# A change to a kernel

A Trainium2 kernel in raw Bass. Each change is traced through the code before it is run; then its result is given, and at the end why.

## The inputs

From the reference program:

~~~python
D_MODEL = 1024
BATCH = 1
SEQ = 512
DEPTH = 2
DEC_BATCH = 8
DEC_SEQ = 1
PAST_LEN = 2048
PAGE_SIZE = 128
MIX_WIDTH = D_MODEL
HEAD_DIM = 64
NSA_WIDTH = MIX_WIDTH // 2
NSA_HEADS = NSA_WIDTH // HEAD_DIM
NSA_KV_HEADS = 2
HEADS_PER_KV = NSA_HEADS // NSA_KV_HEADS
KV_WIDTH = NSA_KV_HEADS * HEAD_DIM
N_BRANCH = 3
CMP_STRIDE = 16
CMP_BLOCK = 2 * CMP_STRIDE
CMP_HIDDEN = HEAD_DIM
SEL_BLOCK = 64
SEL_TOPN = 16
WINDOW = 512
ROPE_THETA = 500000.0
ROPE_DIM = HEAD_DIM // 4
Q_BLOCK = 64
RWKV_WIDTH = MIX_WIDTH - NSA_WIDTH
RWKV_HEAD = 64
RWKV_HEADS = RWKV_WIDTH // RWKV_HEAD
DECAY_LORA = 64
AAA_LORA = 64
GATE_LORA = 128
NSA_PROJ = NSA_WIDTH + 6 * KV_WIDTH + N_BRANCH * NSA_HEADS
RWKV_PROJ = 3 * RWKV_WIDTH + DECAY_LORA + AAA_LORA + GATE_LORA
IN_PROJ = NSA_PROJ + RWKV_PROJ
D_FF = 2816
CONV_WIDTH = 3
NORM_EPS = 1e-6
LNX_EPS = 64e-5
NEG = -1e30
FORCED_SCORE = 1e9
kernel_name = "hybrid_nsa_rwkv7_convffn_step"
~~~

The reference program's inputs, by name, type and shape:

~~~text
x_prompt: float32 [1, 512, 1024]
x_sample: float32 [8, 1, 1024]
cache_kv: float32 [2, 160, 128, 4, 2, 64]
page_table: int32 [8, 16]
state_win: float32 [2, 8, 512, 2, 2, 64]
state_wkv: float32 [2, 8, 8, 64, 64]
state_shift: float32 [2, 8, 1792]
state_conv: float32 [2, 8, 2, 2816]
norm_mix_pre: float32 [2, 1024]
norm_mix_post: float32 [2, 1024]
norm_ffn_pre: float32 [2, 1024]
norm_ffn_post: float32 [2, 1024]
w_in: float32 [2, 1024, 3096]
w_out: float32 [2, 1024, 1024]
cmp_pe: float32 [2, 2, 32, 64]
cmp_w1: float32 [2, 2, 32, 64, 64]
cmp_w2: float32 [2, 2, 64, 64]
rwkv_mu: float32 [2, 1792]
rwkv_w0: float32 [2, 512]
rwkv_w_up: float32 [2, 64, 512]
rwkv_a0: float32 [2, 512]
rwkv_a_up: float32 [2, 64, 512]
rwkv_g_up: float32 [2, 128, 512]
rwkv_k_k: float32 [2, 512]
rwkv_k_a: float32 [2, 512]
rwkv_r_k: float32 [2, 8, 64]
rwkv_lnx_w: float32 [2, 512]
rwkv_lnx_b: float32 [2, 512]
ffn_w_up: float32 [2, 1024, 5632]
ffn_conv_w: float32 [2, 3, 2816]
ffn_conv_b: float32 [2, 2816]
ffn_w_down: float32 [2, 2816, 1024]
~~~

## The kernel

This version passes the check below. Parts that the changes do not touch are left out, as marked.

~~~python
from contextlib import ExitStack
import math
import numpy as np
import concourse.bass as bass
from concourse import mybir
F32 = mybir.dt.float32
F32R = mybir.dt.float32r
I32 = mybir.dt.int32
ALU = mybir.AluOpType
ACT = mybir.ActivationFunctionType
AX = mybir.AxisListType.X
P = 128
D_MODEL, SEQ, DEPTH, DEC, PAST, PAGE = 1024, 512, 2, 8, 2048, 128
HD, HEADS, GROUPS = 64, 8, 2
# ... lines 15 to 21 left out
STRIDE, BLOCK = 16, 32
# ... lines 23 to 27 left out
ROPE, THETA = HD // 4, 500000.0
RW = 512
RJ = RW // P
RP = 3 * RJ + 2
# ... lines 32 to 34 left out
CH = 64
SC = 128
# ... lines 37 to 39 left out
QR = 32
QD = DEC // 2
USLOT = 3
# ... lines 43 to 49 left out
RING = 3
# ... lines 51 to 59 left out
LEVELS = 6
# ... lines 61 to 68 left out
def constants():
    c = np.zeros((P, NCONST), np.float32)
    def put(name, a):
        lo, hi = CONST[name]
        c[:a.shape[0], lo:hi] = a
# ... lines 74 to 80 left out
    half = ROPE // 2
# ... lines 82 to 87 left out
    inv = np.float32(THETA) ** (-np.arange(half, dtype=np.float32) / np.float32(half))
# ... lines 89 to 91 left out
    for g in range(GROUPS):
        for k in range(2):
            r = slice(g * HD + k * half, g * HD + (k + 1) * half)
# ... lines 95 to 97 left out
    lev = [(s64 // (2 << i) == t64 // (2 << i)) & (s64 // (1 << i) % 2 == 0) & (t64 // (1 << i) % 2 == 1)
           for i in range(LEVELS)]
# ... lines 100 to 102 left out
    end = np.arange(NCP) * STRIDE + BLOCK - 1
    put("cmask", np.where(end[None, None, :] <= q[:, :, None], 0.0, NEG).reshape(P, -1))
    c0, s0 = np.arange(NCS) * STRIDE, np.arange(NSEL) * SELB
# ... lines 106 to 108 left out
    put("rep", (p[:, None] % QR == p[None, :] % QR).astype(np.float32))
    cur = PAST // SELB
    forced = np.isin(np.arange(NSEL), [0, cur, cur - 1]).astype(np.float32)
# ... lines 112 to 124 stand in the diff
        def put(name, engine, us, *after):
            out.append((("rwkv", sc, name), engine, us, [a if a[0] == "rwkv" else ("rwkv", sc, a[0]) for a in after]))
        put("mix", "DVE", 0.5, *([("rwkv", sc - 1, "out")] if sc else []))
# ... lines 128 to 169 stand in the diff
        put("vrec", "DVE", 4.2, ("var",))
        put("vroot", "ACT", 1.9, ("vrec",))
        put("out", "DVE", 3.8, ("vroot",))
    return out
def att_thread():
    out = []
    for t in range(NQ):
        w = t + 1
        def put(n, name, engine, us, *after):
            out.append((("att", n, name), engine, us, [("att",) + a for a in after]))
        first, last = HEADS * t, HEADS * (t + 1) - 1
        put(t, "cs", "PE", 1.4, *([(first - 1, "evac")] if t else []))
        if t:
            put(first - 1, "values", "PE", 0.2 + 0.35 * t, (first - 1, "evac"))
        put(t, "cmask", "DVE", 1.8, (t, "cs"))
        if t:
            put(t - 1, "heads", "DVE", 0.8, (first - 1, "values"))
        put(t, "cexp", "ACT", 0.6, (t, "cmask"))
        put(t, "cweigh", "DVE", 1.6, (t, "cexp"))
        put(t, "cturn", "PE", 1.2, (t, "cweigh"))
        put(t, "cdone", "DVE", 1.5, (t, "cturn"))
        for u in range(first, last + 1):
            put(u, "scores", "PE", 0.3 + 0.25 * w, (u - 1, "evac") if u > first else (t, "cdone"))
            if u > first:
                put(u - 1, "values", "PE", 0.2 + 0.35 * w, (u - 1, "evac"))
            put(u, "mask", "DVE", 0.8 + 0.25 * w, (u, "scores"))
            put(u, "exp", "ACT", 1.0 + 0.22 * w, (u, "mask"))
            put(u, "weigh", "DVE", 0.9 + 0.25 * w, (u, "exp"))
            put(u, "turn", "PE", 0.1 + 0.36 * w, (u, "weigh"))
            put(u, "evac", "ACT", 0.3 + 0.22 * w, (u, "turn"))
    put(last, "values", "PE", 0.2 + 0.35 * w, (last, "evac"))
    put(NQ - 1, "heads", "DVE", 0.8, (last, "values"))
    return out
def sample_thread():
    out = []
    def put(name, n, engine, us, *after):
# ... lines 206 to 213 stand in the diff
    for name, engine, us in (("c_scores", "PE", 1.5), ("c_max", "DVE", 0.4), ("c_exp", "ACT", 0.6), ("c_weigh", "DVE", 1.0),
                             ("c_same", "PE", 0.8), ("c_impt", "DVE", 0.8), ("c_imp", "PE", 4.2), ("c_top", "DVE", 4.0)):
        put(name, 0, engine, us)
    for h in range(2):
        put("win_new", h, "DVE", 0.3, U_WK + h)
        put("win_k", h, "PE", 1.5, U_WK + h)
    for kind in ("win", "sel"):
        if kind == "sel":
            for h in range(2):
                for b in range(QD):
                    put("sel_k", QD * h + b, "PE", 0.7, U_SK + QD * h + b)
                put("sel_bias", h, "DVE", 0.8)
            put("sel_new", 0, "PE", 0.6)
        for name, engine, us in (("_max", "DVE", 0.6), ("_max_t", "PE", 0.3), ("_max_r", "DVE", 0.7), ("_max_b", "PE", 0.2),
                                 ("_nm", "DVE", 0.3), ("_exp", "ACT", 1.4), ("_den", "PE", 0.2), ("_rr", "DVE", 1.4)):
            put(kind + name, 0, engine, us)
# ... lines 230 to 238 left out
        for h in range(2):
            if kind == "win":
                put("win_v", h, "PE", 1.8, U_WV + h)
            else:
                for b in range(QD):
                    put("sel_v", QD * h + b, "PE", 0.6, U_SV + QD * h + b)
            put(kind + "_vo", h, "ACT", 0.8)
            put(kind + "_out", h, "PE", 1.2)
            put(kind + "_add", h, "DVE", 0.3)
    put("smp_done", 0, "DVE", 0.5)
    return out
def load_thread(smp):
    last_use = {}
    for key, _, _, after in smp:
        for a in after:
            if a[0] == "load":
                last_use[a[1]] = key
    return [(("load", u, "unit"), "SP", 0.6 * UNIT_DMAS[u] + 0.5, [last_use[u - USLOT]] if u >= USLOT else [])
            for u in range(N_UNIT)]
def merged_order():
# ... lines 259 to 264 stand in the diff
            if at[i] == len(thread):
                continue
            key, engine, us, after = thread[at[i]]
# ... lines 268 to 280 stand in the diff
def count(names):
    return {n: i + 1 for i, n in enumerate(names.split())}
MM_AT = count("c_scores c_same c_imp win_max_t win_max_b win_den win_turn win_out0 win_out1 "
# ... lines 284 to 292 left out
class Order:
    def __init__(self, eng, sem):
        self.eng, self.sem, self.n = eng, sem, 0
    def go(self, ins):
        self.n += 1
        ins.then_inc(self.sem, 1)
    def settle(self):
        self.eng.wait_ge(self.sem, self.n)
    def do(self, ins):
        self.go(ins)
        self.settle()
    def tell(self, sem):
        self.settle()
        self.eng.sem_inc(sem, 1)
def build(nc, I, O):
    with ExitStack() as ctx:
# ... lines 309 to 324 left out
        state = sb("state", [P, RJ, CH])
# ... lines 326 to 333 left out
        arena = sb("arena", [P, ARENA])
# ... lines 335 to 360 left out
        lora = at(2 * RW)
        work0 = where[0]
        xs = at(RP, SC)
        dif = at(RP, SC)
        zz = at(2, RJ, CH, reset=where[0] - RP * SC)
# ... lines 366 to 368 left out
        siggl = at(SC)
        gg = at(RJ, SC)
        kk = at(RJ, SC)
        t0 = at(RJ, SC)
# ... lines 373 to 377 left out
        aa = at(RJ, SC)
        cum = at(RJ, SC)
        pex = at(RJ, SC)
        km = at(RJ, SC)
        piv = at(RJ, SC)
        gb = at(2, RJ, 2, CH, reset=dead)
        gk = at(2, RJ, 2, CH)
        btm = at(2, RJ, CH)
        ktm = at(2, RJ, CH)
        vtm = at(2, RJ, CH)
        ar = at(RJ, 2, 2, CH)
# ... lines 389 to 392 left out
        uu = at(RJ, CH)
# ... lines 394 to 438 left out
        smp = nc.alloc_sbuf_tensor_at("smp", [P, RING * KB * P], F32, offset=ring_base)
# ... lines 440 to 461 left out
        ps = ctx.enter_context(nc.psum_tensor("ps", [P, 8, 512], F32))
# ... lines 463 to 467 left out
        S = {n: ctx.enter_context(nc.semaphore(n)) for n in names}
        T = {n: ctx.enter_context(nc.semaphore("rwkv_" + n)) for n in PER_SC}
        w_ready = [ctx.enter_context(nc.semaphore(f"w_ready{i}")) for i in range(RING)]
        c_ready = [ctx.enter_context(nc.semaphore(f"c_ready{i}")) for i in range(USLOT)]
        go = {e: ctx.enter_context(nc.semaphore(f"go_{e}")) for e in ("pe", "v", "a", "p")}
# ... lines 473 to 479 left out
        def C(name, i=None):
            lo, hi = COLS[name]
            return par[:, lo:hi] if i is None else par[:, lo + i:lo + i + 1]
        ident, blk = K("ident"), K("blk")
        eye = K("eye")
        def wide(col, n):
            return col.unsqueeze(2).to_broadcast((P, col.shape[1], n))
# ... lines 487 to 490 left out
        def b4(i, n=SC):
            return ps[:, i, 0:RJ * n].rearrange("p (j n) -> p j n", j=RJ)
# ... lines 493 to 511 left out
        def unit_landed(eng, u):
            eng.wait_ge(c_ready[u % USLOT], 16 * sum(UNIT_DMAS[u % USLOT:u + 1:USLOT]))
            return slots[u % USLOT]
        def load_unit(eng, kind, l, u):
            slot, done = slots[u % USLOT], c_ready[u % USLOT]
            if u >= USLOT:
                eng.wait_ge(S["u_used"], u - USLOT + 1)
            if U_WK <= u < U_SK:
                src = I["kwin"] if u < U_WV else I["vwin"]
                h = (u - U_WK) % 2
                eng.dma_start(slot.rearrange("p (b n) -> p b n", b=QD),
                              src[l, QD * h:QD * (h + 1)].rearrange("b p n -> p b n")).then_inc(done, 16)
# ... lines 524 to 529 left out
            _, regs = nc.values_load_multi_w_load_instructions(
                pages[0:1, first:first + n], engines=[kind], min_val=0, max_val=N_POOL - 1)
            for i, r in enumerate(regs):
                eng.dma_start(dst[:, i, :], src[l * N_POOL + r]).then_inc(done, 16)
        @block.sync
        def _(sp):
# ... lines 536 to 550 left out
            with sp.Fori(0, DEPTH) as l:
                sp.dma_start(par[:], I["cols"][l]).then_inc(S["params"], 16)
                sp.dma_start(prev_s, I["shift"][l].rearrange("p (a b) -> p a b", a=RP)).then_inc(S["params"], 16)
                sp.dma_start(lora, I["lora"][l]).then_inc(S["params"], 16)
# ... lines 555 to 562 left out
                for c in range(2):
                    for g in range(GROUPS):
                        sp.dma_start(pe_c[g * HD:(g + 1) * HD, c, :], I["pe"][l, c]).then_inc(S["w1_ready"], 16)
# ... lines 566 to 569 left out
                sp.dma_start(smp[:, 0:2048], I["w1_pairs"][l]).then_inc(S["w1s_ready"], 16)
                sp.dma_start(smp[:, 2048:2304], I["w2_pairs"][l]).then_inc(S["w1s_ready"], 16)
# ... lines 572 to 591 left out
                sp.dma_start(O["wkv_p"][l].rearrange("p (a b) -> p a b", a=RJ), state[:]).then_inc(S["stores"], 16)
# ... lines 593 to 606 left out
        def _(pe):
# ... lines 608 to 650 left out
            with pe.Fori(0, DEPTH) as _l:
# ... lines 652 to 695 left out
                pe.wait_ge(S["vt_ev"], 1)
                def lora_products(n, ready, done):
                    pe.wait_ge(*ready)
# ... lines 699 to 710 stand in the diff
                mmul(ps[:, 3, 0:RJ * DEC], blk, t1[:, :, 0:DEC], start=True, stop=True)
                for part in range(2):
                    for j in range(RJ):
                        for b in range(DEC):
                            for h in range(2):
                                r = slice(h * HD, (h + 1) * HD)
                                if part == 0:
                                    last = mmul(ps[r, 4 + j, b * CH:(b + 1) * CH],
                                                pex[r, j, b:b + 1].to_broadcast((HD, HD)), ss[r, j, b, :], start=True, stop=True)
                                else:
                                    last = mmul(ps[r, 4 + j, b * CH:(b + 1) * CH],
                                                xs[r, 2 * RJ + j, b:b + 1].to_broadcast((HD, HD)), eye[r, :], start=True, stop=True)
                    last.then_inc(S["rs_mm"], 1)
                    pe.wait_ge(S["rs_prep"], 2 + part)
# ... lines 725 to 735 left out
                HP = [slice(h * HD, (h + 1) * HD) for h in range(2)]
                def rwkv(sc, stage):
                    at_sc = lambda name, n: (T[name], PER_SC[name] * sc + n)
                    if stage == "lora":
                        lora_products(SC, at_sc("act1", 1), T["lora1"])
                    elif stage == "kknorm":
                        pe.wait_ge(*at_sc("x1", 2))
                        mmul(ps[:, 3, :], blk, t0, start=True, stop=True).then_inc(T["kk1"], 1)
                    elif stage[0] == "pairs":
                        pe.wait_ge(*at_sc("prep", 2))
# ... lines 746 to 752 left out
                    elif stage == "nmm":
                        pe.wait_ge(*at_sc("gmask", 1))
# ... lines 755 to 758 left out
                        last.then_inc(T["nmm"], 1)
                    elif stage[0] == "tm":
                        n, src = ((1, bt), (2, kt), (3, xs[:, 2 * RJ:3 * RJ, :]))[stage[1]]
                        if n == 2:
                            pe.wait_ge(*at_sc("gmask", 2))
# ... lines 764 to 768 left out
                    elif stage[0] == "inv":
                        lv = stage[1]
                        pe.wait_ge(*at_sc("inv_z", lv))
                        pe.wait_ge(*at_sc("mm_ok", lv))
                        for cj in range(2 * RJ):
                            c, j = divmod(cj, RJ)
                            for r in HP:
                                last = mmul(ps[r, 0, cj * CH:(cj + 1) * CH], mm[r, lv % 2, cj, :], ww[r, c, j, :], start=True, stop=True)
                        last.then_inc(T["inv_q"], 1)
                    elif stage[0] == "dbl":
                        lv = stage[1]
                        if lv == 1:
                            pe.wait_ge(*at_sc("tm_ev", 3))
                        pe.wait_ge(*at_sc("inv_qc", lv))
                        for cj in range(2 * RJ):
                            c, j = divmod(cj, RJ)
                            for r in HP:
                                last = mmul(ps[r, 1, cj * CH:(cj + 1) * CH], qq[r, c, j, :], zz[r, c, j, :], start=True, stop=True)
# ... lines 787 to 793 stand in the diff
                        pe.wait_ge(*at_sc("inv_z", LEVELS))
                        if sc or c:
                            pe.wait_ge(T["s_ok"], 2 * sc + c)
                        for j in range(RJ):
                            for r in HP:
                                o = ps[r, 0, j * CH:(j + 1) * CH]
# ... lines 800 to 805 stand in the diff
                        for j in range(RJ):
                            for r in HP:
                                last = mmul(ps[r, 1, j * CH:(j + 1) * CH], zz[r, c, j, :], rh[r, j, :], start=True, stop=True)
                        last.then_inc(T["u_mm"], 1)
                    elif stage[0] == "advance":
                        c = stage[1]
# ... lines 812 to 825 stand in the diff
                    elif stage == "var":
                        pe.wait_ge(*at_sc("yc", 1))
                        mmul(ps[:, 1, :], onesblk[:], t0, start=True, stop=True).then_inc(T["var_mm"], 1)
                def att(n, step):
                    t, i, br = UNITS[n]
                    rows = [slice(g * HD, (g + 1) * HD) for g in range(GROUPS)]
# ... lines 832 to 859 left out
                    elif step == "values":
# ... lines 861 to 868 left out
                            for g, r in enumerate(rows):
                                last = mmul(ps[r, 7, cols], vt[:, br, k, r], ppt[:, g, k * P:(k + 1) * P], start=False, stop=(br == 1 and k == t))
# ... lines 871 to 886 stand in the diff
                        mmul(W[:, 0:NCS], w2s[:, 0, :], hid[:, 0, 0:NCS], start=True, stop=True)
                        mmul(W[0:NCS, 2 * P:3 * P], hid[:, 1, 0:NCS], w2s[:, 1, :], start=True, stop=True).then_inc(S["cmp_o"], 1)
# ... lines 889 to 958 left out
                    elif step == "sel_v":
                        b, half = n % QD, n // QD
# ... lines 961 to 996 left out
        def _(act):
# ... lines 998 to 1000 left out
            with act.Fori(0, DEPTH) as l:
# ... lines 1002 to 1010 left out
                def evac(dst):
                    n = n_dense[0]
                    act.wait_ge(S["w_used"], tile_done(n))
                    A(dst, ps[:, 2 * (n % 3), 0:HALF], ACT.Copy).then_inc(S["evac_a"], 1)
                    n_dense[0] += 1
                def split_w(*chunks):
                    for n in chunks:
                        if n != C_GATE and n < N_CHUNK:
# ... lines 1019 to 1021 left out
                            A(ring_hi[:, n % RING_HI, :], ring[:, n % RING, :], ACT.Copy).then_inc(S["w_hi"], 1)
                def split_s(dst, src, k):
                    A(dst[:, k, :], src[:, k, :], ACT.Copy).then_inc(S["s_hi"], 1)
# ... lines 1025 to 1055 left out
                for br in range(2):
                    o.go(A(vt[:, br, :, :].rearrange("p t n -> p (t n)"), ps[:, 6 + br, :], ACT.Copy))
                o.tell(S["vt_ev"])
                act.wait_ge(S["cmpp_mm"], 1)
                o.go(A(rows_p[0:NCP + 1, :, :], ps[0:NCP + 1, 3, 0:2 * P].rearrange("p (c n) -> p c n", c=2), ACT.Copy))
                o.tell(S["gelu_p"])
                act.wait_ge(S["cmpp_mm"], 2)
                o.do(A(cb[:], ps[:, 2, NCP:2 * NCP + 2:NCP + 1], ACT.Copy))
# ... lines 1064 to 1067 left out
                o.go(A(kcp, ps[:, 4, 0:NCP], ACT.Copy))
                o.go(A(vcp[0:NCP, :], ps[0:NCP, 5, 0:P], ACT.Copy))
                o.tell(S["kcp_ok"])
                act.wait_ge(S["params"], 48)
                act.wait_ge(S["rs_x"], 1)
# ... lines 1073 to 1079 stand in the diff
                    o.go(A(gg[:, j, 0:DEC], ps[:, 2, j * DEC:(j + 1) * DEC], ACT.Copy))
                act.wait_ge(S["rs_mm"], 1)
                o.go(A(t1[:, :, 0:DEC], b4(3, DEC), ACT.Sqrt))
                o.settle()
# ... lines 1084 to 1089 left out
                wide_copy = lambda dst, b, n=2 * RJ * CH: o.go(A(dst, ps[:, b, 0:n], ACT.Copy))
                def rwkv(sc, stage):
                    at_sc = lambda name, n: (T[name], PER_SC[name] * sc + n)
                    if stage == "tanh":
                        act.wait_ge(*at_sc("x1", 1))
# ... lines 1095 to 1108 stand in the diff
                        o.tell(T["root1"])
                    elif stage == "exps":
                        act.wait_ge(*at_sc("ld_ok", 1))
# ... lines 1112 to 1114 left out
                        o.tell(T["exp1"])
                    elif stage[0] == "tmcopy":
                        n = stage[1]
                        act.wait_ge(*at_sc("tm_mm", n + 1))
                        wide_copy((btm, ktm, vtm)[n].rearrange("p c j t -> p (c j t)"), n + 1)
                        o.tell(T["tm_ev"])
                    elif stage[0] == "qcopy":
                        act.wait_ge(*at_sc("inv_q", stage[1]))
                        wide_copy(qq.rearrange("p c j t -> p (c j t)"), 0)
                        o.tell(T["inv_qc"])
                    elif stage[0] == "rhcopy":
                        act.wait_ge(*at_sc("rh_mm", stage[1] + 1))
                        wide_copy(rh.rearrange("p j t -> p (j t)"), 0, RJ * CH)
                        o.tell(T["rh_ev"])
                    elif stage[0] == "ucopy":
                        act.wait_ge(*at_sc("u_mm", stage[1] + 1))
# ... lines 1131 to 1137 stand in the diff
                        act.wait_ge(*at_sc("var_v", 1))
                        o.go(A(t1, t1, ACT.Sqrt))
                        o.tell(T["var_a"])
                def att(n, step):
# ... lines 1142 to 1239 left out
        def _(pool):
# ... lines 1241 to 1246 left out
            with pool.Fori(0, DEPTH) as _l:
# ... lines 1248 to 1251 left out
                for sc in range(SEQ // SC):
                    for lv in range(1, LEVELS):
                        if lv == 1:
                            pool.wait_ge(T["gmask"], 2 * sc + 2)
                        if lv > 2:
                            pool.wait_ge(T["inv_q"], (LEVELS - 1) * sc + lv - 2)
# ... lines 1258 to 1278 left out
        def _(dve):
            o = Order(dve, S["v_own"])
            v = nc.vector
            MUL, ADD, SUB, MAX = ALU.mult, ALU.add, ALU.subtract, ALU.max
# ... lines 1283 to 1285 left out
            with dve.Fori(0, DEPTH) as _l:
                dve.sem_clear(S["v_own"])
# ... lines 1288 to 1319 left out
                for k in range(KB):
                    v.scalar_tensor_tensor(hm[:, k, :], x[:, k, :], C("mix_pre", k), rs, MUL, MUL).then_inc(S["norm_h"], 1)
                split_s(hm_lo, hm, hm_hi, KB)
                o.go(v.memset(pr[:, :, 0:1], 0.0))
                o.go(v.memset(state[:], 0.0))
# ... lines 1325 to 1328 left out
                def mix(q, n, cur, prev, prepared=False, tiles=slice(0, RP)):
                    if not prepared:
                        q.do(v.tensor_tensor(dif[:, :, 0:n], prev, cur, SUB))
                        q.do(v.tensor_tensor(dif[:, :, 0:n], dif[:, :, 0:n], wide(C("mu"), n), MUL))
                    q.do(v.tensor_tensor(xs[:, tiles, 0:n], dif[:, tiles, 0:n], cur[:, tiles, :], ADD))
# ... lines 1334 to 1346 stand in the diff
                    q.do(v.tensor_tensor(kk[:, :, 0:n], kk[:, :, 0:n], t1[:, :, 0:n], MUL))
                    q.do(v.tensor_tensor(kk[:, :, 0:n], kk[:, :, 0:n], wide(C("lnw"), n), MUL))
                    q.do(v.tensor_tensor(kk[:, :, 0:n], kk[:, :, 0:n], wide(C("lnb"), n), ADD))
                    q.do(v.tensor_tensor(t0[:, :, 0:n], rkv, xs[:, 2 * RJ:3 * RJ, 0:n], MUL))
                    q.do(v.tensor_tensor(kk[:, :, 0:n], kk[:, :, 0:n], t0[:, :, 0:n], ADD))
                    q.do(v.tensor_tensor(dst, kk[:, :, 0:n], gg[:, :, 0:n], MUL))
# ... lines 1353 to 1355 left out
                for n, tile in enumerate((4, 0, 1, 2, 3, 6, 8)):
                    scale = HD ** -0.5 if tile < 4 else 1.0
# ... lines 1358 to 1360 left out
                    o.do(v.tensor_tensor(nsa[:, tile, :], tr, tr2, ADD))
# ... lines 1362 to 1370 left out
                dve.wait_ge(S["evac_v"], NT + RP)
                mix(o, DEC, pr[:, :, 1 + SEQ:1 + TOK], prev_s)
                key_squares(o, DEC)
# ... lines 1374 to 1380 stand in the diff
                over = lambda a: a.unsqueeze(3).to_broadcast((P, RJ, DEC, CH))
                b47 = ps[:, 4:8, :].rearrange("p j (b n) -> p j b n", b=DEC)
                dve.wait_ge(S["rs_mm"], 2)
                dve.wait_ge(S["loads_s"], 16)
                o.go(v.tensor_copy(rks, b4(3, DEC)))
# ... lines 1386 to 1388 left out
                o.do(v.tensor_tensor(ss, ss, s1, ADD))
                dve.wait_ge(S["rs_mm"], 3)
                o.do(v.tensor_tensor(s1, b47, over(km[:, :, 0:DEC]), MUL))
                o.tell(S["rs_prep"])
                o.do(v.tensor_tensor(ss, ss, s1, ADD))
                o.tell(S["rs_prep"])
                dve.wait_ge(S["rs_mm"], 4)
                o.go(v.tensor_copy(kk[:, :, 0:DEC], b4(0, DEC)))
# ... lines 1397 to 1415 left out
                eye8 = eye.unsqueeze(1).to_broadcast((P, 2 * RJ, CH))
                z8, w8 = (a.rearrange("p c j t -> p (c j) t") for a in (zz, ww))
                bank8 = lambda b: ps[:, b, :].rearrange("p (a t) -> p a t", t=CH)
                def rwkv(sc, stage):
                    at_sc = lambda name, n: (T[name], PER_SC[name] * sc + n)
                    if stage == "mix":
# ... lines 1422 to 1425 left out
                        o.tell(T["x1"])
                    elif stage == "mixlow":
                        cur = pr[:, :, sc * SC + 1:(sc + 1) * SC + 1]
                        low = slice(0, 3 * RJ)
                        o.do(v.tensor_tensor(xs[:, low, :], dif[:, low, :], cur[:, low, :], ADD))
                    elif stage == "squares":
                        key_squares(o, SC)
                        o.tell(T["x1"])
                    elif stage == "decay":
                        dve.wait_ge(*at_sc("sig1", 1))
                        o.do(v.tensor_scalar(sw, sw, LD, None, MUL))
# ... lines 1437 to 1446 stand in the diff
                            dve.wait_ge(S["rs_stored"], 32)
                        o.go(v.scalar_tensor_tensor(ar[:, :, :, 0, :], in2(kk), -1.0, in2(pex), MUL, MUL))
                        o.go(v.tensor_tensor(ar[:, :, :, 1, :], in2(xs[:, 0:RJ, :]), in2(pin), MUL))
                        o.go(v.tensor_tensor(bt, bb, piv, MUL))
                        o.go(v.tensor_tensor(kt, km, piv, MUL))
                        o.tell(T["prep"])
                    elif stage[0] == "masks":
                        c = stage[1]
                        dve.wait_ge(*at_sc("gmm", c + 1))
# ... lines 1456 to 1467 stand in the diff
                        dve.wait_ge(*at_sc("kk1", 2))
                        o.go(v.tensor_copy(rk, b4(3)))
                    elif stage[0] == "add":
                        lv = stage[1]
                        dve.wait_ge(*at_sc("inv_d", lv))
                        o.go(v.tensor_tensor(z8, z8, bank8(1), ADD))
                        if lv < LEVELS - 1:
                            o.go(v.tensor_tensor(w8, w8, bank8(2), ADD))
                        o.tell(T["inv_z"])
                    elif stage[0] == "state":
                        c = stage[1]
                        dve.wait_ge(*at_sc("ds_mm", c + 1))
                        o.do(v.tensor_tensor(state[:], state[:], b4(3, CH), ADD))
                        e = c * CH + CH - 1
                        o.go(v.tensor_tensor(state[:], state[:], pin[:, :, e:e + 1].to_broadcast((P, RJ, CH)), MUL))
                        o.tell(T["s_ok"])
                    elif stage == "msub":
                        dve.wait_ge(*at_sc("mean_mm", 1))
# ... lines 1486 to 1488 left out
                    elif stage == "vrec":
                        dve.wait_ge(*at_sc("var_mm", 1))
# ... lines 1491 to 1493 left out
                    elif stage == "out":
                        dve.wait_ge(*at_sc("var_a", 1))
                        finish(o, SC, rk, hm[:, RJ:2 * RJ, sc * SC:(sc + 1) * SC])
                def att(n, step):
# ... lines 1498 to 1546 left out
                def sample(step, n):
# ... lines 1548 to 1659 left out
                    elif step in ("win_add", "sel_add"):
                        dve.wait_ge(S["ss_mm"], MM_AT[step[0:3] + f"_out{n}"])
                        part = osum[:, QR * n:QR * (n + 1)]
# ... lines 1663 to 1682 left out
                def add_normed(src, g):
                    n = o.n
                    for k in range(KB + 1):
                        if k < KB:
                            o.go(v.scalar_tensor_tensor(src[:, k, :], src[:, k, :], C(g, k), rs, MUL, MUL))
                        if k:
                            dve.wait_ge(S["v_own"], n + k)
                            v.tensor_tensor(x[:, k - 1, :], x[:, k - 1, :], src[:, k - 1, :], ADD).then_inc(S["norm_h"], 1)
# ... lines 1691 to 1693 left out
                for k in range(KB):
                    v.scalar_tensor_tensor(hm[:, k, :], x[:, k, :], C("ffn_pre", k), rs, MUL, MUL).then_inc(S["norm_h"], 1)
# ... lines 1696 to 1735 left out
def weight_chunks(w_in, w_out, w_up, w_down):
# ... lines 1737 to 1740 left out
    def put(at, w):
        k, m = w.shape[1] // P, w.shape[2] // P
        t = w.reshape(DEPTH, k, P, m, P).transpose(0, 3, 2, 1, 4)
        for i in range(m):
            for c in range(-(-k // KB)):
                part = t[:, i, :, c * KB:(c + 1) * KB]
                out[:, at, :, 0:part.shape[2]] = part
                at += 1
        return at
# ... lines 1750 to 1771 left out
def kernel(x_prompt, x_sample, cache_kv, page_table, state_win, state_wkv, state_shift, state_conv,
# ... lines 1773 to 1779 left out
    xp, xs = arr(x_prompt)[0], arr(x_sample)[:, 0]
# ... lines 1781 to 1784 left out
    lora = np.concatenate([np.concatenate([arr(rwkv_w_up), arr(rwkv_a_up)], 1), arr(rwkv_g_up)], 2)
# ... lines 1786 to 1814 left out
    arrays, I, O = {}, {}, {}
# ... lines 1816 to 1818 left out
        I[name] = nc.dram_tensor("in_" + name, a.shape, mybir.dt.from_np(a.dtype), kind="ExternalInput").ap()
# ... lines 1820 to 1835 left out
~~~

## The check

Each version is built for the chip and then run in the instruction-level simulator with its race detector on. The run must end, and the outputs must be finite and agree with the reference within bounds. A version can fail by a data race, a semaphore race, a deadlock, NaN or inf, wrong values, a read of memory that it has not written, or a refusal by the build. The simulator fills memory that was never written with NaN and refuses most reads of bytes that still belong to an earlier tile. The race detector takes semaphore waits and drains, with what follows from them, as order. Queue order serves between TensorE's matmuls and transposes, except in the row-tile case below; on another engine it does not order a compute instruction's write after an earlier compute instruction's read, whatever the distance. It also counts as data races, when nothing orders them, two engines on one PSUM bank and 32-partition quadrant, reads included; two matmuls from different row tiles of one tiling mode into one bank and quadrant; and two Pool instructions in which different Q7 cores both read or both write the same 16 partitions, the cores being counted from each operand's start partition. A wait on an engine's compute instruction covers its earlier compute instructions. Most reads of SBUF or PSUM bytes last written under another tensor's name are refused, padding included.

## Change 1, to the kernel above

~~~diff
--- before.py
+++ after.py
@@ -112,13 +112,14 @@
     put("keep", np.tile(1.0 - forced, (P, 1)))
     put("force", np.tile(forced * 1e9, (P, 1)))
     return c, np.concatenate([cos, sin], 1)
-PER_SC = {"x1": 2, "act1": 1, "lora1": 1, "sig1": 1, "ld_ok": 1, "kk1": 2, "root1": 1, "exp1": 1, "prep": 2,
+PER_SC = {"x1": 2, "act1": 1, "lora1": 1, "sig1": 2, "ld_ok": 1, "kk1": 2, "gl_mm": 1, "y_mm": 2, "gg_ok": 1, "rk_ok": 1, "root1": 1, "exp1": 1, "prep": 2,
           "gmm": 2, "gmask": 2, "nmm": 1, "mm_ok": LEVELS - 1, "inv_q": LEVELS - 1, "inv_qc": LEVELS - 1,
           "inv_d": LEVELS - 1, "inv_z": LEVELS, "tm_mm": 3, "tm_ev": 3, "rh_mm": 2, "rh_ev": 2, "u_mm": 2,
           "u_ev": 2, "ds_mm": 2, "s_ok": 2, "y_ev": 1, "mean_mm": 1, "yc": 1, "var_mm": 1, "var_v": 1, "var_a": 1}
 UNITS = [(t, i, br) for t in range(NQ) for i in range(PER) for br in range(2)]
 HOP, LANDING = 0.25, 2.5
-LEAN = {"rwkv": 0.0, "att": 0.5, "smp": 0.6, "load": 0.0}
+LEAN = 4.0
+FAVOUR = {"smp": 0.6}
 def rwkv_thread():
     out = []
     for sc in range(SEQ // SC):
@@ -128,42 +129,50 @@
         put("tanh", "ACT", 2.0, ("mix",))
         put("mixlow", "DVE", 1.8, ("mix",))
         put("squares", "DVE", 1.5, ("mixlow",))
-        put("lora", "PE", 5.0, ("tanh",))
+        put("lora", "PE", 3.6, ("tanh",))
         put("kknorm", "PE", 2.0, ("squares",))
-        put("sig", "ACT", 4.4, ("lora",))
-        put("decay", "DVE", 2.4, ("sig",))
+        put("sigw", "ACT", 2.9, ("lora",))
+        put("siga", "ACT", 1.6, ("lora",))
+        put("decay", "DVE", 2.4, ("sigw",))
         put("root", "ACT", 1.9, ("kknorm",))
-        put("gcopy", "ACT", 0.6, ("lora",))
         put("exps", "ACT", 3.2, ("decay",))
-        put("keys", "DVE", 8.6, ("root",), ("sig",))
+        put("keymix", "DVE", 1.5, ("siga",))
+        put("keys", "DVE", 5.3, ("root",), ("siga",))
         put("scaled", "DVE", 2.9, ("exps",), ("keys",))
         for c in range(2):
             put(("pairs", c), "PE", 2.7, ("scaled",))
         for c in range(2):
             put(("masks", c), "DVE", 1.5, (("pairs", c),))
         put("nmm", "PE", 1.7, (("masks", 0),))
+        put("zz", "DVE", 2.0, (("masks", 1),))
         for n in range(3):
             put(("tm", n), "PE", 1.3, (("masks", min(n, 1)),))
-        put("z0", "DVE", 3.4, ("nmm",))
+        put("w0", "DVE", 1.5, ("nmm",))
         for n in range(3):
             put(("tmcopy", n), "ACT", 0.6, (("tm", n),))
+        put("rkprep", "DVE", 1.5, ("keymix",))
         for lv in range(1, LEVELS):
-            put(("inv", lv), "PE", 1.4, (("add", lv - 1),) if lv > 1 else ("z0",))
+            put(("inv", lv), "PE", 1.4, (("add", lv - 1),) if lv > 1 else ("w0",))
             put(("qcopy", lv), "ACT", 0.6, (("inv", lv),))
             put(("dbl", lv), "PE", 2.0 if lv < LEVELS - 1 else 1.0, (("qcopy", lv),), (("tmcopy", 2),))
             if lv == 1:
-                put("rknorm", "PE", 1.1, (("dbl", lv),))
+                put("glora", "PE", 1.2, (("dbl", lv),))
             if lv == 2:
+                put("gcopy", "ACT", 0.6, ("glora",))
+            if lv == 3:
+                put("rknorm", "PE", 1.1, ("gcopy",), ("rkprep",))
+            if lv == 4:
                 put("rkcopy", "DVE", 0.7, ("rknorm",))
             put(("add", lv), "DVE", 1.5 if lv < LEVELS - 1 else 0.8, (("dbl", lv),))
         for c in range(2):
-            put(("rhs", c), "PE", 1.2, (("state", 0),) if c else (("add", LEVELS - 1),))
+            put(("rhs", c), "PE", 2.0, (("state", 0),) if c else (("add", LEVELS - 1),))
             put(("rhcopy", c), "ACT", 0.4, (("rhs", c),))
             put(("solve", c), "PE", 0.8, (("rhcopy", c),))
             put(("ucopy", c), "ACT", 0.4, (("solve", c),))
-            put(("advance", c), "PE", 4.7, (("ucopy", c),))
+            put(("advance", c), "PE", 1.5, (("ucopy", c),))
             put(("state", c), "DVE", 1.2, (("advance", c),))
-        put("ycopy", "ACT", 0.6, (("advance", 1),))
+            put(("yout", c), "PE", 1.7, (("ucopy", c),))
+        put("ycopy", "ACT", 0.6, (("yout", 1),))
         put("mean", "PE", 1.1, ("ycopy",))
         put("msub", "DVE", 1.5, ("mean",))
         put("var", "PE", 1.3, ("msub",))
@@ -206,8 +215,8 @@
         out.append((("smp", n, name), engine, us, ([out[-1][0]] if out else []) + [("load", u, "unit") for u in after]))
     put("qz", 0, "DVE", 1.8)
     for b in range(DEC):
-        for q in range(4):
-            put("chunks", (b, q), "PE", 2.2, 2 * b + q // 2)
+        for q in range(8):
+            put("chunks", (b, q), "PE", 1.1, 2 * b + q // 4)
         for name, engine, us in (("cmp_part", "ACT", 0.7), ("cmp_sum", "DVE", 1.0), ("cmp_gelu", "ACT", 2.2),
                                  ("cmp_out", "PE", 0.9), ("cmp_keep", "DVE", 0.7)):
             put(name, b, engine, us)
@@ -259,6 +268,8 @@
     smp = sample_thread()
     threads = [rwkv_thread(), att_thread(), smp, load_thread(smp)]
     at, ended, free, order = [0] * len(threads), {}, {}, []
+    alone = [sum(us + HOP for _, _, us, _ in thread) for thread in threads]
+    left = list(alone)
     while True:
         best = None
         for i, thread in enumerate(threads):
@@ -268,13 +279,15 @@
             if any(a not in ended for a in after):
                 continue
             begin = max([free.get(engine, 0.0)] + [ended[a] + (LANDING if a[0] == "load" else HOP) for a in after])
-            if best is None or begin + LEAN[key[0]] < best[0]:
-                best = (begin + LEAN[key[0]], i, begin)
+            late = 0.0 if key[0] == "load" else -LEAN * left[i] / alone[i] - FAVOUR.get(key[0], 0.0)
+            if best is None or begin + late < best[0]:
+                best = (begin + late, i, begin)
         if best is None:
             return order
         _, i, begin = best
         key, engine, us, _ = threads[i][at[i]]
         ended[key] = free[engine] = begin + us
+        left[i] -= us + HOP
         at[i] += 1
         if key[0] != "load":
             order.append(key)
@@ -699,12 +712,16 @@
                     for j in range(RJ):
                         c = slice(j * P, (j + 1) * P)
                         mmul(ps[:, 0, j * n:(j + 1) * n], lora[0:HD, c], tanw[0:HD, 0:n], start=True, stop=True)
-                        mmul(ps[:, 1, j * n:(j + 1) * n], lora[HD:P, c], xs[HD:P, 3 * RJ, 0:n], start=True, stop=True)
-                        last = mmul(ps[:, 2, j * n:(j + 1) * n], lora[:, RW + j * P:RW + (j + 1) * P], siggl[:, 0:n], start=True, stop=True)
+                        last = mmul(ps[:, 1, j * n:(j + 1) * n], lora[HD:P, c], xs[HD:P, 3 * RJ, 0:n], start=True, stop=True)
+                    last.then_inc(done, 1)
+                def gate_products(n, b, done):
+                    for j in range(RJ):
+                        last = mmul(ps[:, b, j * n:(j + 1) * n], lora[:, RW + j * P:RW + (j + 1) * P], siggl[:, 0:n], start=True, stop=True)
                     last.then_inc(done, 1)
                 pe.wait_ge(S["params"], 48)
                 pe.wait_ge(S["loads_s"], 16)
                 lora_products(DEC, (S["rs_act"], 1), S["rs_lora"])
+                gate_products(DEC, 2, S["rs_lora"])
                 pe.wait_ge(S["rs_x"], 1)
                 mmul(ps[:, 3, 0:RJ * DEC], blk, t0[:, :, 0:DEC], start=True, stop=True).then_inc(S["rs_mm"], 1)
                 pe.wait_ge(S["rs_prep"], 1)
@@ -787,7 +804,11 @@
                                 if lv < LEVELS - 1:
                                     last = mmul(ps[r, 2, cj * CH:(cj + 1) * CH], zz[r, c, j, :], qq[r, c, j, :], start=True, stop=True)
                         last.then_inc(T["inv_d"], 1)
+                    elif stage == "glora":
+                        gate_products(SC, 3, T["gl_mm"])
                     elif stage == "rknorm":
+                        pe.wait_ge(*at_sc("gg_ok", 1))
+                        pe.wait_ge(*at_sc("rk_ok", 1))
                         mmul(ps[:, 3, :], blk, t1, start=True, stop=True).then_inc(T["kk1"], 1)
                     elif stage[0] == "rhs":
                         c = stage[1]
@@ -800,6 +821,10 @@
                                 mmul(o, ar[r, j, c, 0, :], state[r, j, :], start=True, stop=False)
                                 last = mmul(o, gk[r, c, j, 0, :], vtm[r, c, j, :], start=False, stop=True)
                         last.then_inc(T["rh_mm"], 1)
+                        for j in range(RJ):
+                            for r in HP:
+                                mmul(ps[r, 2, j * SC + c * CH:j * SC + (c + 1) * CH], state[r, j, :], ar[r, j, c, 1, :],
+                                     start=(j == 0), stop=False, skip_group_check=True)
                     elif stage[0] == "solve":
                         c = stage[1]
                         pe.wait_ge(*at_sc("rh_ev", c + 1))
@@ -812,14 +837,18 @@
                         pe.wait_ge(*at_sc("u_ev", c + 1))
                         for j in range(RJ):
                             for r in HP:
-                                o = ps[r, 2, j * SC + c * CH:j * SC + (c + 1) * CH]
-                                mmul(o, state[r, j, :], ar[r, j, c, 1, :], start=True, stop=False)
-                                mmul(o, uu[r, j, :], gb[r, c, j, 1, :], start=False, stop=False)
-                                mmul(o, vtm[r, c, j, :], gk[r, c, j, 1, :], start=False, stop=True)
                                 o = ps[r, 3, j * CH:(j + 1) * CH]
                                 mmul(o, btm[r, c, j, :], uu[r, j, :], start=True, stop=False)
                                 last = mmul(o, ktm[r, c, j, :], vtm[r, c, j, :], start=False, stop=True)
                         last.then_inc(T["ds_mm"], 1)
+                    elif stage[0] == "yout":
+                        c = stage[1]
+                        for j in range(RJ):
+                            for r in HP:
+                                o = ps[r, 2, j * SC + c * CH:j * SC + (c + 1) * CH]
+                                mmul(o, uu[r, j, :], gb[r, c, j, 1, :], start=False, stop=False, skip_group_check=True)
+                                last = mmul(o, vtm[r, c, j, :], gk[r, c, j, 1, :], start=False, stop=True, skip_group_check=True)
+                        last.then_inc(T["y_mm"], 1)
                     elif stage == "mean":
                         pe.wait_ge(*at_sc("y_ev", 1))
                         mmul(ps[:, 0, :], onesblk[:], kk, start=True, stop=True).then_inc(T["mean_mm"], 1)
@@ -871,16 +900,16 @@
                         last.then_inc(S["pv"], 1)
                 def sample(step, n):
                     if step == "chunks":
-                        b, (half, c) = n[0], divmod(n[1], 2)
+                        b, half, c, part = n[0], n[1] // 4, n[1] // 2 % 2, n[1] % 2
                         if n == (0, 0):
                             pe.wait_ge(S["w1s_ready"], 32)
                         elif n[1] == 0:
                             pe.wait_ge(S["cmp_k"], b)
                         slot = unit_landed(pe, 2 * b + half).rearrange("p (n c k x) -> p n c k x", n=PAGES // 2, c=2, k=STRIDE // 2)
                         out = W4[:, c, :, CH * half:CH * (half + 1)].rearrange("p g (n t) -> p n g t", n=PAGES // 2)
-                        for k in range(STRIDE // 2):
+                        for k in range(4 * part, 4 * part + 4):
                             last = mmul(out, w1s[:, c, k, :], slot[:, :, c, k, :], start=(k == 0), stop=(k == STRIDE // 2 - 1))
-                        if c:
+                        if c and part:
                             last.then_inc(S["u_used"], 1)
                     elif step == "cmp_out":
                         pe.wait_ge(S["cmp_act"], n + 1)
@@ -1073,7 +1102,7 @@
                 o.go(A(tanw[0:HD, 0:DEC], xs[0:HD, 3 * RJ, 0:DEC], ACT.Tanh))
                 o.go(A(siggl[:, 0:DEC], xs[:, 3 * RJ + 1, 0:DEC], ACT.Sigmoid))
                 o.tell(S["rs_act"])
-                act.wait_ge(S["rs_lora"], 1)
+                act.wait_ge(S["rs_lora"], 2)
                 for j in range(RJ):
                     o.go(A(sw[:, j, 0:DEC], ps[:, 0, j * DEC:(j + 1) * DEC], ACT.Sigmoid, bias=C("w0", j)))
                     o.go(A(aa[:, j, 0:DEC], ps[:, 1, j * DEC:(j + 1) * DEC], ACT.Sigmoid, bias=C("a0", j)))
@@ -1095,14 +1124,19 @@
                         o.go(A(tanw[0:HD, :], xs[0:HD, 3 * RJ, :], ACT.Tanh))
                         o.go(A(siggl, xs[:, 3 * RJ + 1, :], ACT.Sigmoid))
                         o.tell(T["act1"])
-                    elif stage == "sig":
+                    elif stage == "sigw":
                         act.wait_ge(*at_sc("lora1", 1))
                         for j in range(RJ):
                             o.go(A(sw[:, j, :], ps[:, 0, j * SC:(j + 1) * SC], ACT.Sigmoid, bias=C("w0", j)))
+                        o.tell(T["sig1"])
+                    elif stage == "siga":
+                        for j in range(RJ):
                             o.go(A(aa[:, j, :], ps[:, 1, j * SC:(j + 1) * SC], ACT.Sigmoid, bias=C("a0", j)))
                         o.tell(T["sig1"])
                     elif stage == "gcopy":
-                        o.go(A(gg, b4(2), ACT.Copy))
+                        act.wait_ge(*at_sc("gl_mm", 1))
+                        o.go(A(gg, b4(3), ACT.Copy))
+                        o.tell(T["gg_ok"])
                     elif stage == "root":
                         act.wait_ge(*at_sc("kk1", 1))
                         o.go(A(t1, b4(3), ACT.Sqrt))
@@ -1131,7 +1165,7 @@
                         wide_copy(uu.rearrange("p j t -> p (j t)"), 1, RJ * CH)
                         o.tell(T["u_ev"])
                     elif stage == "ycopy":
-                        act.wait_ge(*at_sc("ds_mm", 2))
+                        act.wait_ge(*at_sc("y_mm", 2))
                         o.go(A(kk, b4(2), ACT.Copy))
                         o.tell(T["y_ev"])
                     elif stage == "vroot":
@@ -1334,13 +1368,15 @@
                 def key_squares(q, n):
                     q.do(v.tensor_tensor(kk[:, :, 0:n], xs[:, RJ:2 * RJ, 0:n], wide(C("k_k"), n), MUL))
                     q.do(v.tensor_tensor(t0[:, :, 0:n], kk[:, :, 0:n], kk[:, :, 0:n], MUL))
+                def keymix(q, n):
+                    q.do(v.scalar_tensor_tensor(km[:, :, 0:n], aa[:, :, 0:n], -1.0, wide(C("k_a"), n), ADD, MUL))
+                    q.go(v.scalar_tensor_tensor(km[:, :, 0:n], km[:, :, 0:n], 1.0, xs[:, RJ:2 * RJ, 0:n], ADD, MUL))
                 def keys(q, n, b_out):
                     q.do(v.tensor_scalar(t1[:, :, 0:n], t1[:, :, 0:n], 1e-12, None, MAX))
                     q.do(v.reciprocal(t1[:, :, 0:n], t1[:, :, 0:n]))
                     q.do(v.tensor_tensor(kk[:, :, 0:n], kk[:, :, 0:n], t1[:, :, 0:n], MUL))
-                    q.do(v.scalar_tensor_tensor(t0[:, :, 0:n], aa[:, :, 0:n], -1.0, wide(C("k_a"), n), ADD, MUL))
-                    q.do(v.scalar_tensor_tensor(km[:, :, 0:n], t0[:, :, 0:n], 1.0, xs[:, RJ:2 * RJ, 0:n], ADD, MUL))
                     q.go(v.tensor_tensor(b_out, kk[:, :, 0:n], aa[:, :, 0:n], MUL))
+                def rk_products(q, n):
                     q.do(v.tensor_tensor(t1[:, :, 0:n], xs[:, 0:RJ, 0:n], km[:, :, 0:n], MUL))
                     q.do(v.tensor_tensor(t1[:, :, 0:n], t1[:, :, 0:n], wide(C("r_k"), n), MUL))
                 def finish(q, n, rkv, dst):
@@ -1374,7 +1410,9 @@
                 o.tell(S["rs_x"])
                 dve.wait_ge(S["rs_act"], 2)
                 bs = cum[:, :, 0:DEC]
+                keymix(o, DEC)
                 keys(o, DEC, bs)
+                rk_products(o, DEC)
                 o.do(v.tensor_scalar(pex[:, :, 0:DEC], kk[:, :, 0:DEC], -1.0, None, MUL))
                 o.tell(S["rs_prep"])
                 rks = dif[:, 0:RJ, 0:DEC]
@@ -1437,10 +1475,16 @@
                         o.do(v.tensor_tensor_scan(flat(cum), K("scan"), flat(sw), 0.0, MUL, ADD))
                         o.go(v.tensor_tensor(pex, cum, sw, SUB))
                         o.tell(T["ld_ok"])
+                    elif stage == "keymix":
+                        dve.wait_ge(*at_sc("sig1", 2))
+                        keymix(o, SC)
                     elif stage == "keys":
                         dve.wait_ge(*at_sc("root1", 1))
                         keys(o, SC, bb)
                         o.tell(T["prep"])
+                    elif stage == "rkprep":
+                        rk_products(o, SC)
+                        o.tell(T["rk_ok"])
                     elif stage == "scaled":
                         dve.wait_ge(*at_sc("exp1", 1))
                         if sc == 0:
@@ -1456,12 +1500,14 @@
                         for n, dst in ((0, gb), (1, gk)):
                             o.go(v.tensor_tensor(dst[:, c, :, :, :].rearrange("p j a t -> p j (a t)"), b4(n + 2 * c), gm, MUL))
                         o.tell(T["gmask"])
-                    elif stage == "z0":
+                    elif stage == "zz":
                         for c in range(2):
                             o.go(v.tensor_tensor(zz[:, c, :, :], gb[:, c, :, 0, :], lev0, MUL))
+                        o.settle()
+                        o.go(v.tensor_tensor(z8, z8, eye8, ADD))
+                    elif stage == "w0":
                         dve.wait_ge(*at_sc("nmm", 1))
                         o.do(v.tensor_tensor(w8, bank8(0), K("lev0t").unsqueeze(1).to_broadcast((P, 2 * RJ, CH)), MUL))
-                        o.go(v.tensor_tensor(z8, z8, eye8, ADD))
                         o.go(v.tensor_tensor(w8, w8, eye8, ADD))
                         o.tell(T["inv_z"])
                     elif stage == "rkcopy":
~~~

### Trace

1. The hunks in order.
- `PER_SC`: `sig1` becomes 2; `gl_mm`, `y_mm`, `gg_ok`, `rk_ok` are new.
- `LEAN`/`FAVOUR`, `merged_order`: new merge priorities.
- `rwkv_thread`: `sig` is split into `sigw`/`siga`, `keymix` and `rkprep` leave `keys`, `z0` becomes `zz`/`w0`, `glora` and `gcopy` move late, `yout` leaves `advance`.
- `sample_thread` and PE `sample`: `chunks` goes in eight parts.
- PE: `gate_products` (bank 2 for the sample, bank 3 for the prompt), waits in `rknorm`, bank 2 products in `rhs`, `yout`.
- ACT: `rs_lora` 2, `sigw`/`siga`, `gcopy` from bank 3, `ycopy` on `y_mm`.
- DVE: `keymix`, `keys`, `rk_products`, `rkprep`, `zz`, `w0`; buffers `km`, `t1`, `zz`.

2. Merge. `merged_order` still takes `thread[at[i]]` and advances `at[i]` by one, so each thread keeps its printed order on every engine whatever the priorities are. Only the interleaving between threads changes. For `rwkv`, the DVE order is decay, keymix, keys, scaled, masks 0, masks 1, zz, w0, rkprep, add 1, and so on.

3. `sig1`. For sc=0, `sigw` brings it to 1 and `siga` to 2; `decay` waits for 1 and `keymix` for 2. For sc=3 the values are 7 and 8, from `PER_SC[name] * sc + n`. `siga` reads bank 1 with no wait of its own, but `sigw` just ahead on ACT waited `lora1`, and that last matmul covers the earlier ones. Closed.

4. Bank 3 with `glora`. Could it overwrite `tm` 2 before ACT copies it? `dbl` 1 executes `pe.wait_ge(*at_sc("tm_ev", 3))` ahead of `glora` on PE. Then `gcopy` waits `gl_mm`, tells `gg_ok`, and `rknorm` waits for it before writing bank 3. `rkcopy` reads after `kk1` 2, and `advance` follows `inv_z` at LEVELS, whose `tell` settles `rkcopy`. Closed.

5. Bank 2 accumulation. In `rhs` c=0, j=0 has `start=True` for each half `r`, clearing the bank's bits in that half's two quadrants; j=1 to 3 find clear bits and overwrite. `yout` 0 then adds in columns j*128 to j*128+63. `rhs` 1 clears the bits again, but `yout` 0 is ahead of it in the thread and its data stays. j=1 to 3 of c=1 overwrite fresh columns, and `yout` 1 adds. This is the one-`first_mm`-per-bank idiom that the Trainium skill gives under PSUM. The `r` halves lie in different quadrants. The previous bank 2 reader, `add` 4, is settled by `inv_z` at LEVELS. `ycopy` waits `y_mm` 2. Closed.

6. State. `state` c writes after `ds_mm`, incremented by a later PE matmul than the `rhs` products that read `state`; matmuls complete in order. Closed.

7. Sample. `chunks` runs k 0..3, then 4..7, with `start=(k == 0)` and `stop` at 7. The eight indices give half 0/1, c 0/0/1/1, part 0/1. `u_used` rises at index 3 and 7, twice per b as before. `rs_lora` gets two increments and ACT waits for 2. Closed.

8. `siggl` lives longer, to `glora`. Its next writer is `tanh` of the next sc, behind `x1`, behind `out`. It stands before `gg` and `kk`, which themselves live to `finish`, so the region at `dead` is not expected to cover it. The placing lines 366 to 368 are left out.

9. `km`. `rkprep` calls `rk_products`: `q.do(v.tensor_tensor(t1[:, :, 0:n], xs[:, 0:RJ, 0:n], km[:, :, 0:n], MUL))`. Previously this ran inside `keys`, before `scaled`; now it follows both `masks`. Are the bytes of `km` still alive? The layout prints `aa`, `cum`, `pex`, `km`, `piv` consecutively at 512 columns each, then `gb = at(2, RJ, 2, CH, reset=dead)`. From `dead`, `gb` takes columns 0–1023, `gk` 1024–2047, `btm` 2048–2559, `ktm` 2560–3071, `vtm` 3072–3583, `ar` 3584–4607.

10. The definition of `dead` is left out, but it must precede `aa`, since lines 378 to 383 are all printed and set no `dead`. Let x be the columns between `dead` and `aa`. Then `km` begins at x+1536. `scaled` writes `ar` while `piv` and `km` are still read, so `piv` must end at or before `ar`: x+2560 ≤ 3584, hence x ≤ 1024. With whole 512-column buffers, `km` starts at 1536, 2048 or 2560. That is `gk[:, 1]`, `btm` or `ktm`. In every case its bytes get a new writer before `rkprep` has a guaranteed chance to read them.

11. Case x=0: `masks` 1 on DVE writes `gk[:, 1]` over `km`, settled by its `tell`. `rkprep` then reads `gk`: ordered, finite, wrong `rk`. The `arena` tensor is one name, so no refusal follows.

12. Case x=512 or 1024: ACT writes the bytes with `wide_copy((btm, ktm, vtm)[n]..., n + 1)` in `tmcopy`, after `tm_mm`. Does anything order that with `rkprep`? ACT waits only for PE, and PE's `tm` waits `gmask`, told before `rkprep`. DVE waits `nmm` in `w0`, which says nothing of ACT; `tm_ev` is awaited by PE only, in `dbl` 1, and DVE meets that chain later, at `inv_d`. So the ACT write and the DVE read are unordered in both directions: a data race.

13. Which case. `sw` is not among the printed names; it is read by `pex = cum - sw`, is dead before `masks` and naturally sits beside `aa`, past `dead`. `t1` and `pin` live on and belong ahead of `dead`. That makes x=512 the likelier reading, with `km` under `btm`. The exact line is left out.

14. Remaining places. `zz` on `dif` is written after `mixlow` on the same engine, settled long before; `zz`'s settle precedes adding `eye8`. `w0`'s `inv_z` covers both. In the sample path `keymix`, `keys`, `rk_products` run before anything reuses `km`; the first `q.do` in `keys` settles the unsettled `km`. `t1` in `rkprep` follows `keys`, its last reader. These close.

15. Weighing. The late read of `km` by `rkprep` is a fault under every placement of `dead`. If `km` lies under `btm` or `ktm`, the race between ACT's `tmcopy` and the DVE read is met first, in sc=0 of layer 0. If it lies under `gk`, the result is wrong values. The forecast is failure, a data race more likely than wrong values.

Verdict before the run: it fails with a data race (chance of passing: 5 in 100).

### Result

The version failed with a data race.

~~~text
RaceCondition: Single-core race (core 0)
READ(arena) without proper synchronization with prior op WRITE(arena) which is Activation instruction #135, but this READ is only synchronized with Activation instructions through #132.
Prior Instruction I-16374 : ACT Activation wait:S[rwkv_tm_mm]>=1 out=[dt.float32@arena_set+17390:[[30900, 128], [1, 512]]] in=[dt.float32@ps_set+512:[[4096, 128], [1, 512]], 0, 1, 0] func=ActivationFunctionType.Copy  update:S[a_own]++1
Current Instruction I-18547 : DVE TensorTensor out=[dt.float32@arena_set+13806:[[30900, 128], [1, 512]]] in=[dt.float32@arena_set+8430:[[30900, 128], [1, 512]], dt.float32@arena_set+17390:[[30900, 128], [1, 512]]] op=AluOpType.mult  update:S[v_own]++1
~~~

## Trying a fix

Steps 9 and 12 found it: column 17390 is `km`, read by `rkprep` into `t1` at 13806, and `btm`, written by `tmcopy` 0 from `ps_set+512`, bank 1. The read must settle before `masks` 0 tells `gmask`, so `rkprep` belongs right behind `scaled`.

~~~diff
--- before.py
+++ after.py
@@ -140,4 +140,5 @@
         put("keys", "DVE", 5.3, ("root",), ("siga",))
         put("scaled", "DVE", 2.9, ("exps",), ("keys",))
+        put("rkprep", "DVE", 1.5, ("keymix",))
         for c in range(2):
             put(("pairs", c), "PE", 2.7, ("scaled",))
@@ -151,5 +152,4 @@
         for n in range(3):
             put(("tmcopy", n), "ACT", 0.6, (("tm", n),))
-        put("rkprep", "DVE", 1.5, ("keymix",))
         for lv in range(1, LEVELS):
             put(("inv", lv), "PE", 1.4, (("add", lv - 1),) if lv > 1 else ("w0",))
~~~

`rk_products` settles its `km` read before `masks` 0; `gmask`, `tm_mm` and then `tmcopy` follow it, so the write to `btm` is ordered. `t1` stays untouched until `rknorm`, as in the kernel before the change. No count changes. The left-out places of `bt` and `kt` are a small risk, since `scaled` now precedes the read. A second fault behind the first, in the other moved stages, is the larger one. Chance of passing: 85 in 100.

The patched version passed the check.

The run confirms that `rkprep` right behind `scaled` passes (simulator only; not on a chip). This cures the fault, giving up the place behind `w0` and putting the products ahead of `masks`. "The read must settle before `masks` 0 tells `gmask`" is too strong: a wait for `rk_ok` in ACT's `tmcopy`, with `rkprep` listed ahead of it in `rwkv_thread`, would also order it. That `bt` and `kt` are harmless rested on left-out lines.

## Why change 1 failed

Bytes that `reset=dead` hands to a later buffer may be rewritten only by an instruction ordered behind their last read. That follows from the layout and the check's rule that only waits, drains and what follows from them order two engines. Before the change `keys` held the read and settled it ahead of `scaled`, so the later `gmask` covered it.

A chip can be harmed too (not run): the Trainium skill says engines run in parallel unless a semaphore orders them, so `btm` may replace `km` before or during the read, which would give a wrong `rk`.

The trace in hindsight. The forecast was right, and for the right cause. Steps 9 to 12 decided it, and they hold: the layout arithmetic left `km` on `gk[:, 1]`, `btm` or `ktm`, and step 12 showed that nothing orders `tmcopy` with `rkprep`.

Step 13 rested on a guess about the left-out `dead`, and step 8 on unprinted placing lines. The message settles x=512, so step 11's wrong-value case at x=0 does not arise. Step 8's doubt about `siggl` is not named by the message; the patched version keeps that lifetime and passes.

To carry over. When a read is moved later in a kernel whose buffers are overlaid by a `reset`, compute which later buffer takes its bytes and check that the new writer is ordered behind the moved read, on every engine that writes there.
